# Rework of the hand-timed opening schedule: context-tile normalisation, its PSUM banks, and the split of the first Q weight

A Trainium2 kernel in Tile, reviewed for correctness before it was run.

## The reference

~~~python
import jax
import jax.numpy as jnp
from jax import lax
import numpy as np
D_MODEL = 2048
BATCH = 1
SEQ = 256
DEPTH = 2
GRID_W = 64
CTX_LEN = 256
EPS = 1e-6
NA_HEADS = 16
NA_HEAD_DIM = 128
NA_WIDTH = NA_HEADS * NA_HEAD_DIM
NA_KH = 8
NA_KW = 16
SSD_HEAD_DIM = 64
SSD_WIDTH = D_MODEL
SSD_HEADS = SSD_WIDTH // SSD_HEAD_DIM
SSD_GROUPS = 8
SSD_HPG = SSD_HEADS // SSD_GROUPS
SSD_STATE = 128
SSD_CONV = 5
SSD_CHUNK = 128
SSD_XBC = SSD_WIDTH + 2 * SSD_GROUPS * SSD_STATE
SC_WIDTH = D_MODEL
SC_CONV = 3
MIX_WIDTH = NA_WIDTH + SSD_WIDTH
COL_Q = 0
COL_GATE_A = COL_Q + NA_WIDTH
COL_Z = COL_GATE_A + NA_WIDTH
COL_K = COL_Z + SSD_WIDTH
COL_V = COL_K + NA_WIDTH
COL_XBC = COL_V + NA_WIDTH
COL_DT = COL_XBC + SSD_XBC
EVEN_IN = COL_DT + 2 * SSD_HEADS
ODD_IN = 4 * SC_WIDTH
N_EVEN = (DEPTH + 1) // 2
N_ODD = DEPTH // 2
kernel_name = 'hybrid_natten_ssd_shortconv_dit'
def rms_norm(x, g):
    xf = x.astype(jnp.float32)
    y = xf * lax.rsqrt(jnp.mean(xf * xf, axis=-1, keepdims=True) + EPS)
    return (y * g.astype(jnp.float32)).astype(x.dtype)
def adaln(cond, w, b):
    m = jax.nn.silu(cond) @ w + b
    return jnp.split(m, 3, axis=-1)
def modulate(h, shift, scale):
    return h * (1 + scale) + shift
def cols(p, start, width, base):
    return p[..., start - base:start - base + width]
def heads(t, n, d):
    return t.reshape(*t.shape[:2], n, d)
def dw_conv(x, w, b=None):
    k = w.shape[0]
    y = lax.conv_general_dilated(x, w[:, None, :], window_strides=(1,), padding=[(k // 2, k // 2)],
                                 dimension_numbers=('NWC', 'WIO', 'NWC'), feature_group_count=x.shape[-1])
    return y if b is None else y + b
def neighbourhood_attention(q, k, v, k_ctx, v_ctx, rpb):
    b, seq, nh, dh = q.shape
    rows = seq // GRID_W
    kh = min(NA_KH, rows)
    scale = dh ** -0.5
    qg = q.reshape(b, rows, GRID_W, nh, dh)
    kg = k.reshape(b, rows, GRID_W, nh, dh)
    vg = v.reshape(b, rows, GRID_W, nh, dh)
    col = jnp.arange(GRID_W)
    col_start = jnp.clip(col - NA_KW // 2, 0, GRID_W - NA_KW)
    in_win = (col[None, :] >= col_start[:, None]) & (col[None, :] < col_start[:, None] + NA_KW)
    mask = jnp.broadcast_to(in_win[:, None, :], (GRID_W, kh, GRID_W)).reshape(GRID_W, kh * GRID_W)
    dc_idx = jnp.clip(col[None, :] - col[:, None], -(NA_KW - 1), NA_KW - 1) + NA_KW - 1
    def row_block(r):
        rs = jnp.clip(r - kh // 2, 0, rows - kh)
        qr = lax.dynamic_index_in_dim(qg, r, axis=1, keepdims=False)
        kb = lax.dynamic_slice_in_dim(kg, rs, kh, axis=1).reshape(b, kh * GRID_W, nh, dh)
        vb = lax.dynamic_slice_in_dim(vg, rs, kh, axis=1).reshape(b, kh * GRID_W, nh, dh)
        dr_idx = rs + jnp.arange(kh) - r + NA_KH - 1
        bias = rpb[:, dr_idx[None, :, None], dc_idx[:, None, :]].reshape(nh, GRID_W, kh * GRID_W)
        s_lat = jnp.einsum('bqhd,bkhd->bhqk', qr, kb).astype(jnp.float32) * scale + bias.astype(jnp.float32)
        s_lat = jnp.where(mask, s_lat, -jnp.inf)
        s_ctx = jnp.einsum('bqhd,bkhd->bhqk', qr, k_ctx).astype(jnp.float32) * scale
        pr = jax.nn.softmax(jnp.concatenate([s_lat, s_ctx], axis=-1), axis=-1).astype(v.dtype)
        return (jnp.einsum('bhqk,bkhd->bqhd', pr[..., :kh * GRID_W], vb)
                + jnp.einsum('bhqk,bkhd->bqhd', pr[..., kh * GRID_W:], v_ctx))
    out = lax.map(row_block, jnp.arange(rows))
    return jnp.moveaxis(out, 0, 1).reshape(b, seq, nh, dh)
def context_attention(q, k, v):
    s = jnp.einsum('bqhd,bkhd->bhqk', q, k).astype(jnp.float32) * q.shape[-1] ** -0.5
    pr = jax.nn.softmax(s, axis=-1).astype(v.dtype)
    return jnp.einsum('bhqk,bkhd->bqhd', pr, v)
def ssd_scan(x, dt, a, bm, cm, h0):
    b, seq = x.shape[:2]
    nc = seq // SSD_CHUNK
    def chunks(t):
        return jnp.moveaxis(t.reshape(b, nc, SSD_CHUNK, *t.shape[2:]), 1, 0)
    tri = jnp.tril(jnp.ones((SSD_CHUNK, SSD_CHUNK), bool))[None, :, :, None, None]
    def step(h, inp):
        xc, dtc, bc, cc = inp
        cs = jnp.cumsum(dtc * a, axis=1)
        seg = cs[:, :, None] - cs[:, None, :]
        decay = jnp.exp(jnp.where(tri, seg, -jnp.inf))
        cb = jnp.einsum('bign,bjgn->bijg', cc, bc)
        w = cb[..., None] * decay * dtc[:, None]
        y = jnp.einsum('bijgr,bjgrp->bigrp', w, xc)
        y = y + jnp.einsum('bign,bgrpn->bigrp', cc, h) * jnp.exp(cs)[..., None]
        to_end = jnp.exp(cs[:, -1:] - cs) * dtc
        h = h * jnp.exp(cs[:, -1])[..., None, None] + jnp.einsum('bjgn,bjgr,bjgrp->bgrpn', bc, to_end, xc)
        return h, y
    h, ys = lax.scan(step, h0, (chunks(x), chunks(dt), chunks(bm), chunks(cm)))
    return jnp.moveaxis(ys, 0, 1).reshape(x.shape), h
def ssd_final_state(x, dt, a, bm):
    cs = jnp.cumsum(dt * a, axis=1)
    to_end = jnp.exp(cs[:, -1:] - cs) * dt
    return jnp.einsum('bjgn,bjgr,bjgrp->bgrpn', bm, to_end, x)
def _flip(t, rev):
    return jnp.flip(t, axis=1) if rev else t
def bidirectional_ssd(lat, con, a, want_ctx):
    xs, dt, bm, cm = lat
    xs_c, dt_c, bm_c, cm_c = con
    b = xs.shape[0]
    y = jnp.zeros_like(xs)
    yc = jnp.zeros_like(xs_c) if want_ctx else None
    for d in range(2):
        rev = d == 1
        if want_ctx:
            h0 = jnp.zeros((b, SSD_GROUPS, SSD_HPG, SSD_HEAD_DIM, SSD_STATE), jnp.float32)
            yc_d, hc = ssd_scan(_flip(xs_c, rev), _flip(dt_c[:, :, d], rev), a[d], _flip(bm_c, rev), _flip(cm_c, rev), h0)
            yc = yc + _flip(yc_d, rev)
        else:
            hc = ssd_final_state(_flip(xs_c, rev), _flip(dt_c[:, :, d], rev), a[d], _flip(bm_c, rev))
        y_d, _ = ssd_scan(_flip(xs, rev), _flip(dt[:, :, d], rev), a[d], _flip(bm, rev), _flip(cm, rev), hc)
        y = y + _flip(y_d, rev)
    return y, yc
def ssd_inputs(p, base, conv_w, conv_b, dt_bias):
    b, seq = p.shape[:2]
    gn = SSD_GROUPS * SSD_STATE
    xbc = jax.nn.silu(dw_conv(cols(p, COL_XBC, SSD_XBC, base), conv_w, conv_b)).astype(jnp.float32)
    xs = xbc[..., :SSD_WIDTH].reshape(b, seq, SSD_GROUPS, SSD_HPG, SSD_HEAD_DIM)
    bm = xbc[..., SSD_WIDTH:SSD_WIDTH + gn].reshape(b, seq, SSD_GROUPS, SSD_STATE)
    cm = xbc[..., SSD_WIDTH + gn:].reshape(b, seq, SSD_GROUPS, SSD_STATE)
    dt_raw = cols(p, COL_DT, 2 * SSD_HEADS, base).astype(jnp.float32).reshape(b, seq, 2, SSD_GROUPS, SSD_HPG)
    dt = jax.nn.softplus(dt_raw + dt_bias.astype(jnp.float32).reshape(2, SSD_GROUPS, SSD_HPG))
    return xs, dt, bm, cm
def gated_group_rmsnorm(y, z, g):
    b, seq = y.shape[:2]
    yz = (y.reshape(b, seq, SSD_WIDTH) * jax.nn.silu(z.astype(jnp.float32))).reshape(b, seq, SSD_GROUPS, -1)
    yz = yz * lax.rsqrt(jnp.mean(yz * yz, axis=-1, keepdims=True) + EPS)
    return (yz.reshape(b, seq, SSD_WIDTH) * g.astype(jnp.float32)).astype(z.dtype)
def na_ssd_mixer(h, hc, w_in, conv_w, conv_b, a_log, dt_bias, d_skip, ssm_norm_g,
                 q_norm_g, k_norm_g, rpb, w_out, update_ctx):
    b, seq, _ = h.shape
    p = h @ w_in
    base = 0 if update_ctx else COL_K
    pc = hc @ w_in[:, base:]
    q = rms_norm(heads(cols(p, COL_Q, NA_WIDTH, 0), NA_HEADS, NA_HEAD_DIM), q_norm_g)
    k = rms_norm(heads(cols(p, COL_K, NA_WIDTH, 0), NA_HEADS, NA_HEAD_DIM), k_norm_g)
    v = heads(cols(p, COL_V, NA_WIDTH, 0), NA_HEADS, NA_HEAD_DIM)
    kc = rms_norm(heads(cols(pc, COL_K, NA_WIDTH, base), NA_HEADS, NA_HEAD_DIM), k_norm_g)
    vc = heads(cols(pc, COL_V, NA_WIDTH, base), NA_HEADS, NA_HEAD_DIM)
    ya = neighbourhood_attention(q, k, v, kc, vc, rpb).reshape(b, seq, NA_WIDTH)
    ya = ya * jax.nn.silu(cols(p, COL_GATE_A, NA_WIDTH, 0))
    a = -jnp.exp(a_log.astype(jnp.float32)).reshape(2, SSD_GROUPS, SSD_HPG)
    d = d_skip.astype(jnp.float32).reshape(SSD_GROUPS, SSD_HPG)[..., None]
    lat = ssd_inputs(p, 0, conv_w, conv_b, dt_bias)
    con = ssd_inputs(pc, base, conv_w, conv_b, dt_bias)
    y_ssd, yc_ssd = bidirectional_ssd(lat, con, a, update_ctx)
    yb = gated_group_rmsnorm(y_ssd + d * lat[0], cols(p, COL_Z, SSD_WIDTH, 0), ssm_norm_g)
    out = jnp.concatenate([ya, yb], axis=-1) @ w_out
    out_c = None
    if update_ctx:
        n_ctx = hc.shape[1]
        qc = rms_norm(heads(cols(pc, COL_Q, NA_WIDTH, 0), NA_HEADS, NA_HEAD_DIM), q_norm_g)
        yac = context_attention(qc, kc, vc).reshape(b, n_ctx, NA_WIDTH) * jax.nn.silu(cols(pc, COL_GATE_A, NA_WIDTH, 0))
        ybc = gated_group_rmsnorm(yc_ssd + d * con[0], cols(pc, COL_Z, SSD_WIDTH, 0), ssm_norm_g)
        out_c = jnp.concatenate([yac, ybc], axis=-1) @ w_out
    return out, out_c
def short_conv_mixer(h, w_in, conv_w, w_out):
    p = h @ w_in
    bg, cg, hv, g = jnp.split(p, 4, axis=-1)
    y = bg * dw_conv(cg * hv, conv_w)
    return (jax.nn.silu(g) * y) @ w_out
def setup_inputs(seed: int = 0) -> dict:
    key = jax.random.key(seed)
    ks = jax.random.split(key, 21)
    nrm = jax.random.normal
    dt0 = jnp.exp(jax.random.uniform(ks[11], (N_EVEN, 2, SSD_HEADS), minval=float(np.log(1e-3)), maxval=float(np.log(1e-1))))
    return {
        'x': nrm(ks[0], (BATCH, SEQ, D_MODEL), jnp.float32),
        'c': nrm(ks[1], (BATCH, D_MODEL), jnp.float32),
        'ctx': nrm(ks[2], (BATCH, CTX_LEN, D_MODEL), jnp.float32),
        'c_ctx': nrm(ks[3], (D_MODEL,), jnp.float32),
        'ada_w': nrm(ks[4], (DEPTH, D_MODEL, 3 * D_MODEL), jnp.float32) * (0.5 * D_MODEL ** -0.5),
        'ada_b': nrm(ks[5], (DEPTH, 3 * D_MODEL), jnp.float32) * 0.02,
        'norm_g': 1.0 + 0.05 * nrm(ks[6], (DEPTH, D_MODEL), jnp.float32),
        'na_ssd_w_in': nrm(ks[7], (N_EVEN, D_MODEL, EVEN_IN), jnp.float32) * D_MODEL ** -0.5,
        'ssd_conv_w': nrm(ks[8], (N_EVEN, SSD_CONV, SSD_XBC), jnp.float32) * SSD_CONV ** -0.5,
        'ssd_conv_b': nrm(ks[9], (N_EVEN, SSD_XBC), jnp.float32) * 0.02,
        'ssd_a_log': jnp.log(jax.random.uniform(ks[10], (N_EVEN, 2, SSD_HEADS), minval=1.0, maxval=16.0)),
        'ssd_dt_bias': dt0 + jnp.log(-jnp.expm1(-dt0)),
        'ssd_d': 1.0 + 0.1 * nrm(ks[12], (N_EVEN, SSD_HEADS), jnp.float32),
        'ssd_norm_g': 1.0 + 0.05 * nrm(ks[13], (N_EVEN, SSD_WIDTH), jnp.float32),
        'q_norm_g': 1.0 + 0.05 * nrm(ks[14], (N_EVEN, NA_HEAD_DIM), jnp.float32),
        'k_norm_g': 1.0 + 0.05 * nrm(ks[15], (N_EVEN, NA_HEAD_DIM), jnp.float32),
        'na_rpb': nrm(ks[16], (N_EVEN, NA_HEADS, 2 * NA_KH - 1, 2 * NA_KW - 1), jnp.float32) * 0.1,
        'na_ssd_w_out': nrm(ks[17], (N_EVEN, MIX_WIDTH, D_MODEL), jnp.float32) * MIX_WIDTH ** -0.5,
        'sc_w_in': nrm(ks[18], (N_ODD, D_MODEL, ODD_IN), jnp.float32) * D_MODEL ** -0.5,
        'sc_conv_w': nrm(ks[19], (N_ODD, SC_CONV, SC_WIDTH), jnp.float32) * SC_CONV ** -0.5,
        'sc_w_out': nrm(ks[20], (N_ODD, SC_WIDTH, D_MODEL), jnp.float32) * SC_WIDTH ** -0.5,
    }
def reference(x, c, ctx, c_ctx, ada_w, ada_b, norm_g, na_ssd_w_in, ssd_conv_w, ssd_conv_b,
              ssd_a_log, ssd_dt_bias, ssd_d, ssd_norm_g, q_norm_g, k_norm_g, na_rpb,
              na_ssd_w_out, sc_w_in, sc_conv_w, sc_w_out):
    for i in range(DEPTH):
        update_ctx = any(j % 2 == 0 for j in range(i + 1, DEPTH))
        needs_ctx = (i % 2 == 0) or update_ctx
        shift, scale, gate = adaln(c, ada_w[i], ada_b[i])
        h = modulate(rms_norm(x, norm_g[i]), shift[:, None], scale[:, None])
        if needs_ctx:
            shift_c, scale_c, gate_c = adaln(c_ctx, ada_w[i], ada_b[i])
            hc = modulate(rms_norm(ctx, norm_g[i]), shift_c, scale_c)
        if i % 2 == 0:
            e = i // 2
            y, yc = na_ssd_mixer(h, hc, na_ssd_w_in[e], ssd_conv_w[e], ssd_conv_b[e], ssd_a_log[e],
                                 ssd_dt_bias[e], ssd_d[e], ssd_norm_g[e], q_norm_g[e], k_norm_g[e],
                                 na_rpb[e], na_ssd_w_out[e], update_ctx)
        else:
            o = i // 2
            y = short_conv_mixer(h, sc_w_in[o], sc_conv_w[o], sc_w_out[o])
            yc = short_conv_mixer(hc, sc_w_in[o], sc_conv_w[o], sc_w_out[o]) if update_ctx else None
        x = x + gate[:, None] * y
        if update_ctx:
            ctx = ctx + gate_c * yc
    return x
_drawn_inputs = setup_inputs
def setup_inputs(seed=0):
    import zlib
    import numpy as np
    out = dict(_drawn_inputs(seed))
    spreads = {}
    factors = {'ctx': 3.036,
     'ssd_conv_b': 8.0,
     'ssd_d': 7.602,
     'ssd_norm_g': 4.706,
     'q_norm_g': 8.0,
     'k_norm_g': 8.0,
     'na_rpb': 64.0}
    for name, (base, spread) in spreads.items():
        noise = np.random.default_rng([zlib.crc32(name.encode()), seed]).standard_normal(out[name].shape)
        drawn = base * np.exp(spread * noise) if base else spread * noise
        out[name] = jnp.asarray(drawn.astype(out[name].dtype))
    for name, factor in factors.items():
        out[name] = (out[name] * factor).astype(out[name].dtype)
    return out
~~~

## The kernel before

This version passed the check below.

Parts that the change does not touch are left out, as marked.

~~~python
from collections import defaultdict, deque
from contextlib import ExitStack
import concourse.bass as bass
import concourse.tile as tile
from concourse import mybir
from concourse._compat import with_exitstack
F32 = mybir.dt.float32
F32R = mybir.dt.float32r
AF = mybir.ActivationFunctionType
ALU = mybir.AluOpType
AX = mybir.AxisListType
D = 2048
KB = 16
EPS = 1e-6
COL_Q, COL_G, COL_Z, COL_K, COL_V, COL_X = 0, 2048, 4096, 6144, 8192, 10240
COL_B, COL_C, COL_DT = 12288, 13312, 14336
_off = {}
_n = 0
for _name, _w in (("c", 16), ("cc", 16), ("g0", 16), ("ab0", 48), ("g1", 16), ("ab1", 48), ("cw", 160), ("cb", 32),
                  ("sg", 16), ("qg", 1), ("kg", 1), ("scw", 48), ("dtb", 1), ("alog", 1), ("dcol", 16)):
    _off[_name] = (_n, _n + _w)
    _n += _w
NSMALL, NFIRST = _n, 96
# ... lines 24 to 28 left out
NCONST, CFIRST = _n, 162
class Plan:
    NAMES = {"PE": "PE", "DVE": "DVE", "Activation": "ACT", "Pool": "POOL", "SP": "SP"}
    RATE = 270.0
# ... lines 33 to 120 left out
def kernel_body(ctx: ExitStack, tc, x, cx, ada0, w0, adaT, w_in, w_out, sc_in, sc_out, rpb, small, const,
                       strict, rows, scr, out):
    nc = tc.nc
    PS = bass.MemoryType.PSUM
    sb = ctx.enter_context(tc.tile_pool(name="sb", bufs=1))
    pj = ctx.enter_context(tc.tile_pool(name="pj", bufs=1, space=PS))
    dr = ctx.enter_context(tc.tile_pool(name="dr", bufs=1, space=bass.MemoryType.DRAM))
    ctx.enter_context(tc.manual_schedule())
    V, S, G, T, DMA = nc.vector, nc.scalar, nc.gpsimd, nc.tensor, nc.sync
    DMA2 = nc.scalar
    plan = Plan()
    E = plan.add
    def st(shape, tag, dt=F32, name=None):
        return sb.tile(list(shape), dt, tag=tag, name=name or tag, bufs=1)
    def drt(shape, name):
        return dr.tile(list(shape), F32, name="dram_" + name)
    GEM = (range(0, 16), range(16, 48), range(48, 64))
    NTMP, NHALF, NRAW, NW = 9, 8, 5, 3
    free_t = [st([128, 512], f"tmp{k}") for k in range(NTMP)]
    free_h = [st([128, 256], f"half{k}") for k in range(NHALF)]
    free_b = [pj.tile([128, 512], F32, tag=f"bank{k}", name=f"bank{k}", bufs=1) for k in range(8)]
    free_r = [st([128, 1024], f"raw{k}") for k in range(NRAW)]
    places = [st([128, 2112], f"w{k}", F32R) for k in range(NW)]
    WH = [t[:, :1024] for t in places]
    WL = [t[:, 1024:2048] for t in places]
# ... lines 146 to 154 left out
    PT = [PTs[:, k] for k in range(2)]
# ... lines 156 to 169 left out
    def mm(o, l, r, start, stop):
        if start:
            bits[o.tensor.name] = o.shape[0] == 128 and o.shape[-1] == 512
        E(T.matmul(o, l, r, start=start, stop=stop, skip_group_check=True))
    def turn(o, i):
        k = i.shape[0]
        bits[o.tensor.name] = False
# ... lines 177 to 179 left out
    HOR = ((urgent, 4500.0), (side, 2500.0), (back, 1500.0))
# ... lines 181 to 305 left out
    W_ = lambda eng, *aps, nb=0: (eng, aps, nb)
# ... lines 307 to 311 left out
    P_ = lambda n: sm[:, _off[n][0]:_off[n][1]]
    C_ = lambda n: cs_[:, _coff[n][0]:_coff[n][1]]
    ident, strip, mask, mid, mhalf = C_("ident"), C_("strip"), C_("mask"), C_("mid"), C_("mhalf")
    U, ONES, L = strip[:, 0:128], strip[:, 128:256], strip[:, 256:384]
    loads, wq = deque(), deque()
    pos = dict(load=0, split=0, use=0)
    RAW, HL = {}, {}
    onload = {}
    later = deque()
    DOTS, WHOLE = (3, 4, 5, 6, 7), ()
# ... lines 322 to 324 left out
    ngem = [0]
    def issue():
        while (loads or later) and (free_r or (loads and callable(loads[0]))):
            if loads and loads[0] is None:
                if not gate[0]:
                    return
                loads.popleft()
                continue
            if loads and callable(loads[0]):
                loads.popleft()()
                continue
            if later and (not loads or (ngem[0] < loads[0][7] and len(RAW) - ngem[0] >= 5 - loads[0][7])):
                kind, key, w, r0, nb, c0, n = later.popleft()
                ngem[0] += 1
            elif loads:
                kind, key, w, r0, nb, c0, n, _ = loads.popleft()
            else:
                return
            raw = raw_()
            v = raw[:, :nb * n].rearrange("p (b c) -> p b c", b=nb)
            if w is ada0 or w is w0 or w is adaT:
                E(DMA.dma_start(raw, w[r0]))
            else:
                E(DMA.dma_start(v, w[r0:r0 + nb * 128, c0:c0 + n].rearrange("(b p) c -> p b c", p=128)))
            RAW[key] = (raw, v)
    nw = [0]
    room = [2]
    def weight(w, r0, nb, c0, n):
        loads.append(("w", nw[0], w, r0, nb, c0, n, room[0]))
        nw[0] += 1
    lows = deque()
    free_w, in_use = deque(range(NW)), deque()
    def place():
        in_use.append(free_w.popleft())
        return in_use[-1]
    def split():
        k = pos["split"]
        raw, v = RAW.pop(k)
        nb, n = v.shape[1], v.shape[2]
        w = place()
        if n == 64:
            while lows:
                low_part()
            W = WH[w].rearrange("p (b c) -> p b c", b=nb)
            E(S.copy(W[:, :, :64], v))
            E(V.tensor_tensor(out=W[:, :, 64:], in0=v, in1=W[:, :, :64].bitcast(F32), op=ALU.subtract))
            HL[k] = (W, None)
            pos["split"] += 1
            give_raw(raw)
            issue()
            return
        H, Lo = (places[w][:, 16:1040], places[w][:, 1040:2064]) if k in shifted else (WH[w], WL[w])
        H, Lo = (t[:, :nb * n].rearrange("p (b c) -> p b c", b=nb) for t in (H, Lo))
        if k >= nw[0] - 3:
            E(V.tensor_tensor(out=v, in0=v, in1=gate3[0].unsqueeze(1).to_broadcast([128, 2, 512]), op=ALU.mult))
        E(S.copy(H, v))
        lows.append((k, H, Lo, v, raw))
        pos["split"] += 1
    def low_part():
        k, H, Lo, v, raw = lows.popleft()
        E(V.tensor_tensor(out=Lo, in0=v, in1=H.bitcast(F32), op=ALU.subtract))
        HL[k] = (H, Lo)
        give_raw(raw)
        issue()
    def lows_try():
        while lows and not hold[0] and plan.ready([lows[0][1]]) <= max(plan.t["PE"], plan.t["DVE"]) + 200:
            low_part()
    def cast_half(b):
        if not b:
            place()
            pos["split"] += 1
        raw, v = RAW[0]
        E((S.copy, V.tensor_copy)[b](WH[0].rearrange("p (b c) -> p b c", b=2)[:, b], v[:, b]))
    def low_half0(b):
        raw, v = RAW[0]
        H, Lo = (w[0].rearrange("p (b c) -> p b c", b=2) for w in (WH, WL))
        E(V.tensor_tensor(out=Lo[:, b], in0=v[:, b], in1=H[:, b].bitcast(F32), op=ALU.subtract))
        if b:
            RAW.pop(0)
            give_raw(raw)
            issue()
    def splits_try():
        if hold[0] or static[0]:
            return
        lows_try()
        while free_w and pos["split"] in RAW:
            if plan.ready([RAW[pos["split"]][1]]) > max(plan.t["PE"], plan.t["ACT"]) + 300:
                return
            split()
            lows_try()
    def use(ahead=0):
        k = pos["use"] + ahead
        while pos["split"] <= k:
            while pos["split"] not in RAW:
                issue()
                if pos["split"] not in RAW:
                    force(lambda: pos["split"] in RAW, (urgent, side, back))
            split()
        while k not in HL:
            low_part()
        splits_try()
        return HL.pop(k)
    def used():
        pos["use"] += 1
        w = in_use.popleft()
        if w is not None:
            free_w.append(w)
        splits_try()
    def q_ada(j, *parts):
        for part in range(2):
            if parts and part not in parts:
                continue
            for q in range(4):
# ... lines 438 to 443 left out
    def q_proj(w, c0, nc_, rows=D):
        room[0] = 2 if w is w_in and c0 >= COL_K else 1
        nb = 1024 // nc_
        for r0 in range(0, rows, nb * 128):
            if w is w_in and (COL_G <= c0 < COL_K or COL_C <= c0 < COL_DT):
                shifted.add(nw[0])
            weight(w, r0, nb, c0, nc_)
    def give_raw(raw):
        if raw.tensor.name not in once_names and not (started[0] and raw.tensor.name in spare_names):
            free_r.append(raw)
    def later_loads():
        started[0] = True
# ... lines 456 to 460 left out
    CX = lambda a: COL_X + a * 512
    CK, CV, CQ, CG = (lambda a: COL_K + a * 512), (lambda a: COL_V + a * 512), (lambda a: a * 512), (lambda a: COL_G + a * 512)
# ... lines 463 to 485 left out
    NAMES = {j: "KVQXB" if j == 7 else "XVQBK" if j % 2 == 0 else "KVQBX" for j in range(1, 8)}
# ... lines 487 to 552 left out
    XS = {}
# ... lines 554 to 562 left out
    x_load(1)
    issue()
    bs1 = st([128, 16], "bs1")
    E(V.tensor_scalar(out=bs1, in0=P_("ab0")[:, 16:32], scalar1=1.0, scalar2=None, op0=ALU.add))
    xnT = [st([128, 512], ("Bl", "Cl")[kb] if kb < 2 else f"hL{kb}", name=f"xm{kb}") for kb in range(KB)]
    rx = st([128, 4], "rx")
    def square(t, q, act):
        xt, jk, o = XS[4 * t + q], tmp(), ssq[:, 4 * t + q:4 * t + q + 1]
        if act:
# ... lines 572 to 574 left out
        give(free_t, jk)
    def factor0(t):
        E(V.tensor_reduce(out=rx[:, t:t + 1], in_=ssq[:, 4 * t:4 * t + 4], axis=AX.X, op=ALU.add))
        rstd(rx[:, t:t + 1], rx[:, t:t + 1], D, EPS, 1)
    def scale_x(t, q):
        xt = XS[4 * t + q]
        if q % 2 == 0:
            E(S.mul(xt, xt, rx[:, t:t + 1]))
        else:
            E(V.tensor_scalar(out=xt, in0=xt, scalar1=rx[:, t:t + 1], scalar2=None, op0=ALU.mult))
    xcol = lambda t, kb: XS[4 * t + kb // 4][:, (kb % 4) * 128:(kb % 4) * 128 + 128]
    opened = {}
    def pair_turn(k2, c):
        ps = opened[k2, c] = bank()
        for k in range(2):
            for i in range(2):
                turn(ps[:, k * 256 + i * 128:k * 256 + (i + 1) * 128], xcol(2 * c + i, 2 * k2 + k))
    def pair_copy(k2, c, k):
        ps, o = opened[k2, c], slice(256 * c, 256 * c + 256)
        E((V.tensor_copy if k else S.copy)(xnT[2 * k2 + k][:, o], ps[:, 256 * k:256 * k + 256]))
        if k:
            give(free_b, opened.pop((k2, c)))
    hH, hL = [None] * KB, [None] * KB
    def mm_act(ps, actH, actL, H, Lo, first, last):
# ... lines 599 to 649 left out
    def part_gen(j, key, t, o, p):
        yield when(lambda: j == 0 or ("part", j - 1, key, t) in got)
        yield W_("ACT" if j == 0 else "DVE", p)
        if j == 0:
            E(S.copy(o, p))
        else:
            E(V.tensor_tensor(out=o, in0=o, in1=p, op=ALU.add))
# ... lines 657 to 664 left out
    def rows_out(col, dst, n=16):
        yield W_("PE", col, nb=1)
        ps = bank()
        turn(ps[:n, :128], col)
        yield W_("DVE", ps)
        E(V.tensor_copy(rowt[:n, :], ps[:n, :128]))
# ... lines 671 to 680 left out
    def dot(j, q, c):
        raw = RAW["dot", j, q][0]
        b, h = (q // 2, q % 2) if q < 4 else (2 + q % 2, q < 6)
        E(V.tensor_tensor_reduce(out=(csb, raw)[c], in0=raw, in1=full[c][:, h * 1024:h * 1024 + 1024], scale=1.0,
                                 scalar=0.0, op0=ALU.mult, op1=ALU.add, accum_out=part_[:, b, c, h:h + 1]))
        if c:
            RAW.pop(("dot", j, q))
            give_raw(raw)
            issue()
        if c and q == 3:
            k2 = slice(2 * j, 2 * j + 2)
            S_ = S0[:, k2, :]
            E(V.tensor_reduce(out=S_, in_=part_[:, 0:2], axis=AX.X, op=ALU.add))
            E(V.tensor_tensor(out=S_, in0=S_, in1=P_("ab0")[:, k2].unsqueeze(2).to_broadcast([128, 2, 2]), op=ALU.add))
        if c and q == (7 if j in WHOLE else 5):
            k2 = slice(2 * j, 2 * j + 2)
            A_ = A0[:, k2, :]
            if q == 7:
                E(V.tensor_reduce(out=A_, in_=part_[:, 2:4], axis=AX.X, op=ALU.add))
                E(V.tensor_tensor(out=A_, in0=A_, in1=bs1[:, k2].unsqueeze(2).to_broadcast([128, 2, 2]), op=ALU.add))
            else:
                E(V.tensor_tensor(out=A_, in0=A_, in1=part_[:, 2:4, :, 1], op=ALU.add))
            E(V.tensor_tensor(out=A_, in0=A_, in1=g0[:, k2].unsqueeze(2).to_broadcast([128, 2, 2]), op=ALU.mult))
    n_dot = [0]
    def gemv_gen():
        yield when(lambda: "dots" in got)
        for q, blocks in enumerate(GEM):
            for h in range(2):
                yield W_("SP", crow, csb)
                E(DMA.dma_start(csb, crow[0, h * 1024:(h + 1) * 1024].partition_broadcast(128)))
                for m in blocks:
                    yield when(lambda: ("gem", m, h) in RAW and (n_dot[0] < plan.t["PE"] / 9600.0 - 22 or plan.ready([RAW["gem", m, h][0]]) + 1500 <= plan.t["DVE"]))
                    yield W_("DVE", RAW["gem", m, h][0], csb)
                    raw, _ = RAW.pop(("gem", m, h))
                    ngem[0] -= 1
                    n_dot[0] += 1
                    E(V.tensor_tensor_reduce(out=raw, in0=raw, in1=csb, scale=1.0, scalar=0.0, op0=ALU.mult, op1=ALU.add,
                                             accum_out=gp[:, h, m:m + 1]))
                    give_raw(raw)
                    issue()
            yield W_("DVE", gp)
            p2 = lambda lo, n: (gp[:, 0, lo:lo + n], gp[:, 1, lo:lo + n])
# ... lines 723 to 746 left out
    def kv(j, key, t, HLo):
        ps, = [carry.pop(0)] if j == 7 and carry else banks(1)
        rows_(j, key, t, ps, HLo, j == 0 or key != "K" or t == 3, True)
        spawn(urgent, part_gen(j, key, t, pars[key][t], ps))
# ... lines 751 to 770 left out
    def ada_q(j, part, q):
        if q == 0:
            adab[j, part] = bank(False)
        ps = adab[j, part]
        raw, v = RAW.pop(("ada", j, part, q))
        for g in range(4):
            mm(ps[32 * g:32 * g + 32, :256], cpad[:, 4 * q + g, :], v[:, g, :], q == 0, q == (1 if j in DOTS else 3))
        give_raw(raw)
        issue()
    def ada_copy(j, part):
        ps = adab.pop((j, part))
        Rt = half()
        E(S.copy(Rt, ps[:, :256]))
        return j, part, ps, Rt
    def ada_sum(j, part):
# ... lines 786 to 788 left out
    def ada_turns(j, part, ps, Rt):
        for b in range(2):
            turn(ps[:, 256 + b * 128:384 + b * 128], Rt[:, b * 128:(b + 1) * 128])
        give(free_h, Rt)
    def ada_out(j, part, ps, Rt):
        k2 = slice(2 * j, 2 * j + 2)
        bc = lambda ap: ap.unsqueeze(2).to_broadcast([128, 2, 2])
        p2 = (A0, S0)[part][:, k2, :]
        E(V.tensor_reduce(out=p2, in_=ps[:, 256:].rearrange("p (b g c) -> p b c g", b=2, c=32)[:, :, 0:2, :],
# ... lines 798 to 813 left out
    def h_low(kb):
        hL[kb] = st([128, 512], f"hL{kb}", F32R, name=f"hL{kb}")
        E(V.tensor_tensor(out=hL[kb], in0=hfs[kb], in1=hH[kb].bitcast(F32), op=ALU.subtract))
        give(free_t, hfs.pop(kb))
    def cast(i):
        if pos["split"] <= i:
            assert pos["split"] == i and free_w and i in RAW, (i, pos, list(free_w), sorted(k for k in RAW if type(k) is int))
            split()
    def low(i):
        while lows and lows[0][0] <= i:
            low_part()
    carry = []
    restored, waiting = {}, {}
    AHEAD = {0: 3, 1: 4, 2: 5, 3: 6, 4: 7, 5: 13, 6: 14, 7: 15}
    REST = {1: (13, 14, 15), 6: (3, 4, 5, 6, 7)}
    REST.update({j: (3, 4, 5, 6, 7, 13, 14, 15) for j in (2, 3, 4, 5)})
    def restore(key, t, ps):
        assert bits[ps.tensor.name], ps.tensor.name
        E(S.copy(ps, pars[key][t]))
        restored[ps.tensor.name] = True
    def block(j):
# ... lines 835 to 843 left out
        for s_, i in ((0, w + 2), (4, w + 3), (8, w + 4), (10, w + 5), (13, w + 6)):
            pre[s_].append(lambda i=i: cast(i))
        for s_, (kb, k) in zip(hs, ((2 * n, 0), (2 * n, 1), (2 * n + 1, 0), (2 * n + 1, 1))):
            pre[s_].append(lambda kb=kb, k=k: h_act(kb, k))
# ... lines 848 to 854 left out
        D_ = lambda s_, *a: after[s_].append(lambda: dot(*a))
        L_ = lambda s_, i: after[s_].append(lambda: low(i))
# ... lines 857 to 875 left out
        for s_, (key, t) in enumerate(run_):
# ... lines 877 to 885 left out
            if key in "KVX":
                if not first:
                    ps = carry.pop(0)
                elif waiting.get((j, s_)) is not None:
                    ps, first = waiting.pop((j, s_)), False
                elif s_ in rest_:
                    ps, first = bank(True), False
# ... lines 893 to 913 left out
            out_s = s_ < 13 and ps is not None
            if out_s and restored.pop(ps.tensor.name, False):
                E(S.copy(pars[key][t], ps))
                give(free_b, ps)
                out_s = False
# ... lines 919 to 935 left out
    def first():
# ... lines 937 to 946 left out
        def opened_gate():
            gate[0] = True
            give(free_r, *more)
            issue()
        def high(kb, c):
            if hH[kb] is None:
                hH[kb] = st([128, 512], f"hH{kb}", F32R, name=f"hH{kb}")
            k = c.start // 256
            E(S.activation(hH[kb][:, c], xnT[kb][:, c], AF.Identity, scale=A0[:, kb, k:k + 1], bias=S0[:, kb, k:k + 1]))
        def rest(kb, c):
            hf = box["hf", kb, c.start] = tmp()
            k = c.start // 256
            E(V.tensor_scalar(out=hf[:, c], in0=xnT[kb][:, c], scalar1=A0[:, kb, k:k + 1], scalar2=S0[:, kb, k:k + 1],
                              op0=ALU.mult, op1=ALU.add))
        def lows_(kb, c):
            if hL[kb] is None:
                hL[kb] = st([128, 512], f"hL{kb}", F32R, name=f"hL{kb}")
            hf = box.pop(("hf", kb, c.start))
            E(V.tensor_tensor(out=hL[kb][:, c], in0=hf[:, c], in1=hH[kb][:, c].bitcast(F32), op=ALU.subtract))
            give(free_t, hf)
        def weights(k):
            HLo = use()
            box["w", k] = HLo
        def prod(key, t, k, term, ps, first_, last):
            H, Lo = box["w", key]
            tt = slice(t * 128, (t + 1) * 128)
            mm(ps, (hH, hL, hH)[term][k][:, tt], (H, H, Lo)[term][:, k], first_, last)
        def out_(key, t):
            ps = box.pop((key, t))
            E(S.copy(pars[key][t], ps))
            give(free_b, ps)
        def raw_turn(t):
            ps = box["x", t] = bank()
            for k in range(2):
                turn(ps[:, k * 128:k * 128 + 128], xcol(t, k))
        def raw_copy(t):
            for k in range(2):
                E(S.copy(xnT[k][:, t * 128:t * 128 + 128], box["x", t][:, k * 128:k * 128 + 128]))
        def r_turn(t):
            turn(box["x", t][:, 256:384], rx[:, t:t + 1].to_broadcast([128, 128]))
        def r_scale(t, k):
            ps = box["x", t]
            o = xnT[k][:, t * 128:t * 128 + 128]
            E(V.tensor_tensor(out=o, in0=o, in1=ps[:, 256:384], op=ALU.mult))
            if k:
                give(free_b, box.pop(("x", t)))
        lat = slice(0, 256)
        psQ = [bank(), bank()]
        w3 = "KVQ"
        for t, a, b in ((0, 5.2, 6.0), (0, 6.4, 6.65), (1, 8.0, 8.0), (1, 9.3, 9.6)):
            q = 0 if (t, a) in ((0, 5.2), (1, 8.0)) else 2
            at_(a, square, t, q, True)
            at_(b, square, t, q + 1, False)
        at_(0.0, warm, 6)
        at_(7.4, factor0, 0)
        at_(10.4, factor0, 1)
        for q, t in ((1, 8.81), (0, 8.85), (3, 9.2), (2, 10.1)):
            at_(t, scale_x, 0, q)
        for q, t in ((0, 11.3), (1, 11.3), (3, 11.8), (2, 12.0)):
            at_(t, scale_x, 1, q)
        def half_turn(k2, i):
            if not i:
                opened[k2, 0] = bank()
            for k in range(2):
                turn(opened[k2, 0][:, k * 256 + i * 128:k * 256 + (i + 1) * 128], xcol(i, 2 * k2 + k))
        for k2, t, t2 in ((0, 11.2, 12.45), (1, 11.4, 12.65), (2, 13.7, 13.9), (3, 14.15, 14.35), (4, 15.15, 15.35),
                          (5, 16.5, 16.7), (6, 17.5, 17.7), (7, 17.95, 18.15)):
            at_(t, half_turn, k2, 0)
            at_(t2, half_turn, k2, 1)
            at_(t2 + 0.25, pair_copy, k2, 0, 0)
            at_(t2 + 0.3, pair_copy, k2, 0, 1)
        for q, t in enumerate((10.6, 11.9, 13.2, 14.6)):
            at_(t, ada_q, 0, 0, q)
        for q, t in enumerate((15.7, 17.0, 18.4, 19.6)):
            at_(t, ada_q, 0, 1, q)
        at_(15.1, lambda: box.update(A=ada_copy(0, 0)))
        at_(16.25, lambda: ada_turns(*box["A"]))
        at_(16.6, lambda: ada_out(*box["A"]))
        at_(18.4, opened_gate)
# ... lines 1026 to 1032 left out
        for kb, a, d, l in ((0, 21.8, 21.75, 22.35), (1, 22.3, 23.3, 23.65)):
            at_(a, high, kb, lat)
            at_(d, rest, kb, lat)
            at_(l, lows_, kb, lat)
        at_(22.7, low_half0, 0)
        at_(23.8, low_half0, 1)
        def k_lat(k, term):
            for t in range(2):
                if k == 0 and term == 0:
                    box["K", t] = bank()
                H, Lo = (w[0].rearrange("p (b c) -> p b c", b=2) for w in (WH, WL))
                tt = slice(t * 128, (t + 1) * 128)
                mm(box["K", t], (hH, hL, hH)[term][k][:, tt], (H, H, Lo)[term][:, k], k == 0 and term == 0, k == 1 and term == 2)
        shift = -0.8
        for k, term, t in ((0, 0, 22.35), (0, 1, 22.8), (1, 0, 23.25), (0, 2, 23.7), (1, 1, 24.15), (1, 2, 24.6)):
            at_(t - shift, k_lat, k, term)
        def high_terms(key, t):
            ps = psQ[t] if key == "Q" else bank()
            box[key, t] = ps
            k_ = "KVQ".index(key)
            H = WH[k_].rearrange("p (b c) -> p b c", b=2)
            tt = slice(t * 128, (t + 1) * 128)
            for k in range(2):
                mm(ps, hH[k][:, tt], H[:, k], k == 0, False)
                mm(ps, hL[k][:, tt], H[:, k], False, False)
        def low_terms(key, t):
            k_ = "KVQ".index(key)
            Lo = WL[k_].rearrange("p (b c) -> p b c", b=2)
            tt = slice(t * 128, (t + 1) * 128)
            for k in range(2):
                mm(box[key, t], hH[k][:, tt], Lo[:, k], False, key != "Q" and k == 1)
            if key == "Q":
                box.pop((key, t))
        at_(23.2, cast, 1)
        at_(25.4, low, 1)
        for t in range(2):
            at_(25.1 + 0.9 * t, high_terms, "V", t)
            at_(26.9 + 0.45 * t, low_terms, "V", t)
        at_(24.25, square, 2, 0, True)
        at_(25.05, square, 2, 2, True)
        at_(24.65, square, 2, 1, False)
        at_(26.65, square, 2, 3, False)
        at_(27.4, factor0, 2)
        at_(26.0, cast, 2)
        at_(28.5, low, 2)
        for t in range(2):
            at_(27.8 + 0.9 * t, high_terms, "Q", t)
            at_(29.6 + 0.45 * t, low_terms, "Q", t)
        at_(27.05, out_, "K", 0)
        at_(27.6, square, 3, 0, True)
        at_(27.75, square, 3, 1, False)
        at_(28.5, square, 3, 2, True)
        at_(29.95, square, 3, 3, False)
        at_(28.05, raw_turn, 2)
        at_(28.41, raw_copy, 2)
        at_(31.45, raw_copy, 3)
        at_(28.06, r_turn, 2)
        at_(29.45, r_scale, 2, 0)
        at_(29.5, r_scale, 2, 1)
        at_(30.0, factor0, 3)
        at_(31.0, out_, "K", 1)
        at_(32.1, out_, "V", 0)
        at_(31.3, raw_turn, 3)
        at_(31.31, r_turn, 3)
        at_(32.1, r_scale, 3, 0)
        at_(32.15, r_scale, 3, 1)
        for t, t0 in ((2, 29.6), (3, 32.2)):
            c = slice(t * 128, t * 128 + 128)
            for k in range(2):
                at_(t0 + 0.45 * k, high, k, c)
                at_(t0 + 0.3 + 0.65 * k, rest, k, c)
                at_(t0 + 0.65 + 0.65 * k, lows_, k, c)
        def ctx_high(t, k):
            tt = slice(t * 128, (t + 1) * 128)
            for key in "KV":
                if k == 0:
                    box[key, t] = bank()
                for w in (WH, WL):
                    mm(box[key, t], hH[k][:, tt], w["KV".index(key)].rearrange("p (b c) -> p b c", b=2)[:, k],
                       k == 0 and w is WH, False)
        def ctx_low(t, k):
            tt = slice(t * 128, (t + 1) * 128)
            for key in "KV":
                mm(box[key, t], hL[k][:, tt], WH["KV".index(key)].rearrange("p (b c) -> p b c", b=2)[:, k], False, k == 1)
        def free_q():
            free_w.append(in_use[2])
            in_use[2] = None
        def free_kv():
            for k in range(3):
                HL.pop(k, None)
                pos["use"] += 1
                w = in_use.popleft()
                if w is not None:
                    free_w.append(w)
        at_(30.5, free_q)
        for t, t0 in ((2, 30.6), (3, 33.3)):
            for k in range(2):
                at_(t0 + 0.9 * k, ctx_high, t, k)
                at_(t0 + 1.8 + 0.46 * k, ctx_low, t, k)
        at_(36.0, free_kv)
        at_(33.1, cast, 3)
        at_(34.2, low, 3)
        at_(34.15, out_, "V", 1)
        at_(34.7, out_, "K", 2)
        at_(35.25, out_, "V", 2)
        at_(35.8, out_, "K", 3)
        at_(36.4, out_, "V", 3)
        at_(37.0, cast, 4)
        at_(38.0, low, 4)
        def x_tile(b):
            if b == 0:
                weights("X")
            H, Lo = box["w", "X"]
            ps = box["X", b] = bank()
            bb = slice(b * 128, (b + 1) * 128)
            for k in range(2):
                mm(ps, H[:, k, bb], hH[k], k == 0, False)
                mm(ps, H[:, k, bb], hL[k], False, False)
                mm(ps, Lo[:, k, bb], hH[k], False, k == 1)
            if b == 3:
                used()
        def b_tile(k):
            nonlocal psB0
            if k == 0:
                weights("B")
                psB0 = [bank(), bank()]
            H, Lo = box["w", "B"]
            for t in range(2):
                tt = slice(t * 128, (t + 1) * 128)
                mm(psB0[t], H[:, k, tt], hH[k], k == 0, False)
                mm(psB0[t], H[:, k, tt], hL[k], False, False)
                mm(psB0[t], Lo[:, k, tt], hH[k], False, False)
            if k == 1:
                used()
        for b, t in enumerate((36.05, 37.4, 40.85, 44.9)):
            at_(t, x_tile, b)
            at_(t + 1.45, out_, "X", b)
        for q, t in enumerate((35.2, 34.8, 35.7, 35.9)):
            at_(t if q % 2 else t, scale_x, 2, q)
        for q, t in enumerate((37.7, 36.4, 37.0, 39.3)):
# ... lines 1173 to 1188 left out
        for kb, t in ((2, (45.75, 46.35, 45.6, 46.0, 47.7, 48.1)), (3, (48.0, 48.6, 48.55, 49.0, 49.4, 49.8))):
            for k in range(2):
                c = slice(256 * k, 256 * k + 256)
                for f, t0 in zip((high, rest, lows_), (t[k], t[2 + k], t[4 + k])):
                    at_(t0, f, kb, c)
        at_(44.65, cast, 5)
        at_(46.45, low, 5)
        at_(46.95, cast, 6)
        at_(50.3, low, 6)
        def crow_turn():
            ps = box["crow"] = bank()
            turn(ps[:32, :128], csil)
        def crow_copy():
            ps = box.pop("crow")
            E(V.tensor_copy(rowt[:32, :], ps[:32, :128]))
            give(free_b, ps)
# ... lines 1205 to 1237 left out
    KT, KL = st([128, 4, 512], "KT", F32R), st([128, 4, 512], "KL", F32R)
    QT, QL = st([128, 4, 256], "QT", F32R), st([128, 4, 256], "QL", F32R)
# ... lines 1240 to 1252 left out
    def put_mix(i, o):
        if free_rows[0] > i % 16:
            yield W_("ACT", o)
            hl = st([128, 2, 256], f"hH{i}" if i < 16 else f"hL{i - 16}", F32R, name=f"mix{i}")
            E(S.copy(hl[:, 0], o))
            yield W_("DVE", hl[:, 0])
            E(V.tensor_tensor(out=hl[:, 1], in0=o, in1=hl[:, 0].bitcast(F32), op=ALU.subtract))
            mH[i] = hl
            give(free_h, o)
# ... lines 1262 to 1276 left out
    def first_v():
        for t in range(2):
            yield from turn_v(t)
        yield from turned_v(0)
    def kq_gen(key, a, ps, nt, stat, dst, low, banked):
        for t in range(nt):
            yield W_("ACT", ps[t])
# ... lines 1284 to 1291 left out
        def norm(t):
            kn = kns[t] = tmp()
            E(V.tensor_tensor(out=four(kn), in0=ps[t].rearrange("p (h d) -> p h d", h=4),
                              in1=stat[:, 4 * t:4 * t + 4].unsqueeze(2).to_broadcast([128, 4, 128]), op=ALU.mult))
            if banked:
                give(free_b, ps[t])
# ... lines 1298 to 1301 left out
        for hp in (0, 2):
            yield W_("PE", kns[0], kns[1], nb=1)
            pt = bank()
            for k in range(2):
                o = pt[:, k * 256:k * 256 + 256].rearrange("p (c r) -> p r c", r=4)
                for t in range(2):
                    turn(o[:, 2 * t:2 * t + 2, :], kns[t][:, (hp + k) * 128:(hp + k + 1) * 128])
            yield W_("ACT", pt)
            hh = slice(hp, hp + 2)
            if key == "K":
                if hp:
                    give(free_t, kns[0], kns[1])
                i = pt.rearrange("p (h k c) -> p h k c", h=2, k=2)
                dh_, dl_ = (x_[:, hh, :].rearrange("p h (k c) -> p h k c", k=4)[:, :, 0::3, :] for x_ in (dst, low))
                E(S.copy(dh_, i))
                yield W_("DVE", dst[:, hh, :])
                E(V.tensor_tensor(out=dl_, in0=i, in1=dh_.bitcast(F32), op=ALU.subtract))
            else:
                if hp:
                    give(free_t, kns[0], kns[1])
                i, dh_, dl_ = pt, dst[:, hh, :].rearrange("p h c -> p (h c)"), low[:, hh, :].rearrange("p h c -> p (h c)")
                E(S.mul(dh_, i, gqk))
                yield W_("DVE", dst[:, hh, :])
                E(V.scalar_tensor_tensor(out=dl_, in0=i, scalar=gqk, in1=dh_.bitcast(F32), op0=ALU.mult, op1=ALU.subtract))
            give(free_b, pt)
        for t in range(2, nt):
            yield W_("PE", kns[t], nb=1)
            pt = bank()
            for h in range(4):
                turn(pt[:, h * 128:(h + 1) * 128], kns[t][:, h * 128:(h + 1) * 128])
            o = slice(t * 128 - 128, t * 128)
            yield W_("ACT", pt)
            give(free_t, kns[t])
            E(S.copy(dst[:, :, o], four(pt)))
            yield W_("DVE", dst[:, :, o])
            E(V.tensor_tensor(out=low[:, :, o], in0=four(pt), in1=dst[:, :, o].bitcast(F32), op=ALU.subtract))
            give(free_b, pt)
        got.add((key, a))
    def v_gen(a, ps):
        yield when(lambda: not (attn[0] < 8 * a))
        for t in range(4):
            on_dve = a == 3 and t % 2
            yield W_("DVE" if on_dve else "ACT", ps[t])
            E(V.tensor_copy(Vt[:, t, :], ps[t]) if on_dve else S.copy(Vt[:, t, :], ps[t]))
            give(free_b, ps[t])
            if t == 1:
# ... lines 1348 to 1362 left out
    BLOCKS = ((1, 2, slice(0, 256)), (2, 3, slice(0, 256)), (0, 0, slice(0, 160)), (3, 1, slice(96, 256)))
    PHL, VHL = [], [st([128, 4, 128], f"V{k}", F32R) for k in "HL"]
    s4s = [st([128, 8], f"s4_{k}") for k in range(4)]
    def head_gen(a, h):
# ... lines 1367 to 1373 left out
        for o_, m_ in ((0, mask[:, 0:32]), (304, mid), (608, mask[:, 32:64])):
            n_ = m_.shape[-1]
            bv = bf[:, o_:o_ + 4 * n_].rearrange("p (c r) -> p c r", r=4)
            E(V.tensor_tensor(out=bv, in0=bv, in1=m_.unsqueeze(2).to_broadcast([128, n_, 4]), op=ALU.add))
        sps = {}
        span = lambda qt: slice(96 * qt, 96 * qt + 416)
# ... lines 1380 to 1406 left out
        def trans(qt):
            pt = bank()
            for kt in range(3 if qt == 0 else 4):
                i_ = sps[0][:, 384:512] if qt and kt == 0 else sps[qt][:, kt * 128:(kt + 1) * 128]
                turn(pt[:, kt * 128:(kt + 1) * 128], i_)
            if qt:
                give(free_t, *[sps[k] for k in range(2)])
# ... lines 1414 to 1441 left out
        PHL_ = PHL[0]
        PH, PL = PHL_[:, 0], PHL_[:, 1]
        for qt in range(2):
# ... lines 1445 to 1448 left out
            for o_, sl, n in hs_:
                E(S.copy(o_, of(pt, sl, n)))
            yield W_("DVE", *[o_ for o_, _, _ in hs_])
            for (o_, sl, n), (l_, _, _) in zip(hs_, ls_):
                E(V.tensor_tensor(out=l_, in0=of(pt, sl, n), in1=o_.bitcast(F32), op=ALU.subtract))
            give(free_b, pt)
        yield ("cap", 0, 0)
# ... lines 1456 to 1458 left out
        VH, VL = VHL
# ... lines 1460 to 1716 left out
    def group_gen(s, gi):
# ... lines 1718 to 1724 left out
        CB = tmp()
# ... lines 1726 to 1855 left out
    for k in range(2):
        W, _ = use()
# ... lines 1858 to 1983 left out
    def norm_gen():
# ... lines 1985 to 2012 left out
        def spread(t):
# ... lines 2014 to 2018 left out
            got.add(("r", t))
        def low(kb, tt):
            E(V.scalar_tensor_tensor(out=hls[kb][:, 1, tt], in0=late[kb][:, tt], scalar=S1[:, kb:kb + 1],
                                     in1=hls[kb][:, 0, tt].bitcast(F32), op0=ALU.add, op1=ALU.subtract))
            for t in range(2):
                if tt.start <= t * 128 < tt.stop:
                    got.add(("h1", kb, t))
        def high(kb, tt):
            if kb not in hls:
                hls[kb] = st([128, 2, 256], f"hL{kb}", F32R, name=f"h1_{kb}")
# ... lines 2029 to 2095 left out
    NTAIL, NSTOP = 13, 15
# ... lines 2097 to 2262 left out
    LAST = ((1, 0, 256), (0, 0, 512), (1, 256, 512))
# ... lines 2264 to 2317 left out
_INS = ['x', 'cx', 'ada0', 'w0', 'adaT', 'w_in', 'w_out', 'sc_in', 'sc_out', 'rpb', 'small', 'const', 'strict', 'rows', 'scr']
def kernel(**inputs):
# ... lines 2320 to 2370 left out
    for n in _INS:
        a = np.ascontiguousarray(arr[n])
        arrays[f"in_{n}"] = a
        args.append(nc.dram_tensor(f"in_{n}", a.shape, mybir.dt.from_np(a.dtype), kind="ExternalInput").ap())
    args.append(nc.dram_tensor("out_0", (256, D), F32, kind="ExternalOutput").ap())
# ... lines 2376 to 2380 left out
~~~

## The change

The opening of the first layer is re-timed so that TensorE reaches the context-tile products sooner, with the events now written as one table grouped by engine. The raw transposes and the transposed row factor of a context tile get separate PSUM banks, so the raw bank can be returned as soon as ScalarE has copied it and the factor can arrive later. The third weight (Q) is cast and its low part formed in two halves. Later events such as `cast 3`, `low 3`, `free_kv` and most of the K/V evacuations move earlier to match.

~~~diff
--- before.py
+++ after.py
@@ -376,9 +376,10 @@
         H, Lo = (places[w][:, 16:1040], places[w][:, 1040:2064]) if k in shifted else (WH[w], WL[w])
         H, Lo = (t[:, :nb * n].rearrange("p (b c) -> p b c", b=nb) for t in (H, Lo))
         if k >= nw[0] - 3:
             E(V.tensor_tensor(out=v, in0=v, in1=gate3[0].unsqueeze(1).to_broadcast([128, 2, 512]), op=ALU.mult))
-        E(S.copy(H, v))
+        for b in range(nb if k == 2 else 1):
+            E(S.copy(H[:, b], v[:, b]) if k == 2 else S.copy(H, v))
         lows.append((k, H, Lo, v, raw))
         pos["split"] += 1
     def low_part():
         k, H, Lo, v, raw = lows.popleft()
@@ -400,8 +401,17 @@
         H, Lo = (w[0].rearrange("p (b c) -> p b c", b=2) for w in (WH, WL))
         E(V.tensor_tensor(out=Lo[:, b], in0=v[:, b], in1=H[:, b].bitcast(F32), op=ALU.subtract))
         if b:
             RAW.pop(0)
+            give_raw(raw)
+            issue()
+    def low_half2(b):
+        k, H, Lo, v, raw = lows[0]
+        assert k == 2
+        E(V.tensor_tensor(out=Lo[:, b], in0=v[:, b], in1=H[:, b].bitcast(F32), op=ALU.subtract))
+        if b:
+            lows.popleft()
+            HL[k] = (H, Lo)
             give_raw(raw)
             issue()
     def splits_try():
         if hold[0] or static[0]:
@@ -981,16 +991,18 @@
                 turn(ps[:, k * 128:k * 128 + 128], xcol(t, k))
         def raw_copy(t):
             for k in range(2):
                 E(S.copy(xnT[k][:, t * 128:t * 128 + 128], box["x", t][:, k * 128:k * 128 + 128]))
+            give(free_b, box.pop(("x", t)))
         def r_turn(t):
-            turn(box["x", t][:, 256:384], rx[:, t:t + 1].to_broadcast([128, 128]))
+            ps = box["r", t] = bank()
+            turn(ps[:, :128], rx[:, t:t + 1].to_broadcast([128, 128]))
         def r_scale(t, k):
-            ps = box["x", t]
+            ps = box["r", t]
             o = xnT[k][:, t * 128:t * 128 + 128]
-            E(V.tensor_tensor(out=o, in0=o, in1=ps[:, 256:384], op=ALU.mult))
+            E(V.tensor_tensor(out=o, in0=o, in1=ps[:, :128], op=ALU.mult))
             if k:
-                give(free_b, box.pop(("x", t)))
+                give(free_b, box.pop(("r", t)))
         lat = slice(0, 256)
         psQ = [bank(), bank()]
         w3 = "KVQ"
         for t, a, b in ((0, 5.2, 6.0), (0, 6.4, 6.65), (1, 8.0, 8.0), (1, 9.3, 9.6)):
@@ -1062,47 +1074,8 @@
             for k in range(2):
                 mm(box[key, t], hH[k][:, tt], Lo[:, k], False, key != "Q" and k == 1)
             if key == "Q":
                 box.pop((key, t))
-        at_(23.2, cast, 1)
-        at_(25.4, low, 1)
-        for t in range(2):
-            at_(25.1 + 0.9 * t, high_terms, "V", t)
-            at_(26.9 + 0.45 * t, low_terms, "V", t)
-        at_(24.25, square, 2, 0, True)
-        at_(25.05, square, 2, 2, True)
-        at_(24.65, square, 2, 1, False)
-        at_(26.65, square, 2, 3, False)
-        at_(27.4, factor0, 2)
-        at_(26.0, cast, 2)
-        at_(28.5, low, 2)
-        for t in range(2):
-            at_(27.8 + 0.9 * t, high_terms, "Q", t)
-            at_(29.6 + 0.45 * t, low_terms, "Q", t)
-        at_(27.05, out_, "K", 0)
-        at_(27.6, square, 3, 0, True)
-        at_(27.75, square, 3, 1, False)
-        at_(28.5, square, 3, 2, True)
-        at_(29.95, square, 3, 3, False)
-        at_(28.05, raw_turn, 2)
-        at_(28.41, raw_copy, 2)
-        at_(31.45, raw_copy, 3)
-        at_(28.06, r_turn, 2)
-        at_(29.45, r_scale, 2, 0)
-        at_(29.5, r_scale, 2, 1)
-        at_(30.0, factor0, 3)
-        at_(31.0, out_, "K", 1)
-        at_(32.1, out_, "V", 0)
-        at_(31.3, raw_turn, 3)
-        at_(31.31, r_turn, 3)
-        at_(32.1, r_scale, 3, 0)
-        at_(32.15, r_scale, 3, 1)
-        for t, t0 in ((2, 29.6), (3, 32.2)):
-            c = slice(t * 128, t * 128 + 128)
-            for k in range(2):
-                at_(t0 + 0.45 * k, high, k, c)
-                at_(t0 + 0.3 + 0.65 * k, rest, k, c)
-                at_(t0 + 0.65 + 0.65 * k, lows_, k, c)
         def ctx_high(t, k):
             tt = slice(t * 128, (t + 1) * 128)
             for key in "KV":
                 if k == 0:
@@ -1123,21 +1096,33 @@
                 pos["use"] += 1
                 w = in_use.popleft()
                 if w is not None:
                     free_w.append(w)
+        ctx_t = [slice(t * 128, t * 128 + 128) for t in (2, 3)]
+        for t_, f, *a in (
+                (25.1, high_terms, "V", 0), (26.0, high_terms, "V", 1), (26.95, raw_turn, 2), (27.0, low_terms, "V", 0),
+                (27.45, low_terms, "V", 1), (27.9, high_terms, "Q", 0), (28.8, r_turn, 2), (28.81, high_terms, "Q", 1),
+                (29.7, low_terms, "Q", 0), (30.15, low_terms, "Q", 1), (29.65, raw_turn, 3), (30.6, ctx_high, 2, 0),
+                (30.3, r_turn, 3), (31.51, ctx_high, 2, 1), (32.4, ctx_low, 2, 0), (32.85, ctx_high, 3, 0),
+                (33.75, ctx_high, 3, 1), (34.65, ctx_low, 2, 1), (35.1, ctx_low, 3, 0), (35.55, ctx_low, 3, 1),
+                (23.2, cast, 1), (24.25, square, 2, 0, True), (25.05, square, 2, 2, True), (25.9, out_, "K", 0),
+                (26.0, cast, 2), (27.5, raw_copy, 2), (27.6, square, 3, 0, True), (28.9, high, 0, ctx_t[0]),
+                (28.95, high, 1, ctx_t[0]), (28.8, square, 3, 2, True), (30.5, out_, "K", 1), (32.1, cast, 3),
+                (32.2, out_, "V", 0), (30.4, raw_copy, 3), (31.9, high, 0, ctx_t[1]), (31.95, high, 1, ctx_t[1]),
+                (32.6, out_, "V", 1),
+                (24.65, square, 2, 1, False), (25.4, low, 1), (26.65, square, 2, 3, False), (27.4, factor0, 2),
+                (27.5, low_half2, 0), (28.0, low_half2, 1), (28.85, r_scale, 2, 0), (28.87, r_scale, 2, 1),
+                (28.5, square, 3, 1, False), (30.0, square, 3, 3, False), (30.45, factor0, 3), (31.0, rest, 0, ctx_t[0]),
+                (31.1, lows_, 0, ctx_t[0]), (30.55, r_scale, 3, 0), (30.56, r_scale, 3, 1), (31.8, rest, 1, ctx_t[0]),
+                (31.9, lows_, 1, ctx_t[0]), (32.0, rest, 0, ctx_t[1]), (32.1, lows_, 0, ctx_t[1]),
+                (32.2, rest, 1, ctx_t[1]), (32.3, lows_, 1, ctx_t[1]), (32.5, low, 3)):
+            at_(t_, f, *a)
         at_(30.5, free_q)
-        for t, t0 in ((2, 30.6), (3, 33.3)):
-            for k in range(2):
-                at_(t0 + 0.9 * k, ctx_high, t, k)
-                at_(t0 + 1.8 + 0.46 * k, ctx_low, t, k)
-        at_(36.0, free_kv)
-        at_(33.1, cast, 3)
-        at_(34.2, low, 3)
-        at_(34.15, out_, "V", 1)
+        at_(35.6, free_kv)
         at_(34.7, out_, "K", 2)
         at_(35.25, out_, "V", 2)
-        at_(35.8, out_, "K", 3)
-        at_(36.4, out_, "V", 3)
+        at_(35.7, out_, "K", 3)
+        at_(36.3, out_, "V", 3)
         at_(37.0, cast, 4)
         at_(38.0, low, 4)
         def x_tile(b):
             if b == 0:
~~~

## The check

The check is the build for the chip, then a run in the instruction-level simulator with its race detector on. The run must end, and the outputs must be finite and agree with the reference within bounds. The ways it can end:

A. it passes
B. a data race: two accesses to the same memory (SBUF, PSUM or DRAM) that nothing orders, a PSUM bank conflict among them
C. a semaphore race: a wait that different increments can meet, or an increment or clear that is not ordered with a wait and can change what the wait sees
D. deadlock or hang: instructions wait on each other for ever, whether the build finds the cycle, the simulator stops, or the run times out
E. NaN or inf turns up in an output or on the way
F. wrong values: finite, but they differ from the reference by more than the check allows
G. a read of memory that was never written or still holds another tile's data, or an access out of bounds
H. the build refuses the kernel: no space, an operand or instruction that the hardware rules do not allow, or a check of the builder such as low-precision accumulation
I. the chip stops the program with an error

## The review, before the run

The `at_` entries are registered out of time order, both before and after the change. `x_tile` at 36.05 is registered before `scale_x` at 35.2, for example. The closures must therefore run sorted by key. Tile orders a reader after a writer only if the writer was traced first, so each key pair has to respect its data dependency.

**PSUM banks.**
- `psQ` holds 2, and K0/K1 bring the count to 4.
- V0 makes 5, `out_ K 0` (25.9) makes 4, and V1 makes 5.
- `raw_turn 2` makes 6, its copy 5, `r_turn 2` 6, and `r_scale` 5.
- `raw_turn 3` (29.65) makes 6 and `r_turn 3` (30.3) makes 7.
- `raw_copy 3`, `out_ K 1` and `r_scale 3` bring it down to 4.
- `ctx_high 2` makes 6, the V0/V1 exits 4, and `ctx_high 3` 6.

The visible peak is 7 of 8, the same as before. The new `box["r", t]` is given back once, at `k == 1`, and `box["x", t]` once in `raw_copy`. The Trainium skill's page "PSUM — Partial Sum Buffer" makes simultaneous access to one bank and quadrant an error; Tile's tracked dependencies cover these accesses.

**Q weight halves.**
- `cast 2` (26.0) appends entry 2 after `low 1` (25.4) has removed entry 1, so `lows[0]` is 2 for both `low_half2` calls (27.5, 28.0).
- Both halves of `Lo` exist before `low_terms Q` (29.7).
- `H[:, b]` and `v[:, b]` are both [128, 512].

**Weight places.**
- Q is last read at 30.15, and `free_q` is at 30.5.
- `cast 3` (32.1) takes place 2.
- `ctx_low 3 1` (35.55) precedes `free_kv` (35.6), and `x_tile 0` follows at 36.05 with `HL[3]` set at 32.5.
- In the old schedule no visible raw buffer is returned between 32.1 and 33.1, so `3 in RAW` should hold as before.

**Context tile 2.**
- `square 2 3` 26.65, `factor0 2` 27.4, `raw_copy` 27.5, `r_turn` 28.8, `r_scale` 28.85/28.87, `high` 28.9/28.95. This order is correct.
- `rest`/`lows_` finish by 31.9, before `ctx_low 2 0` at 32.4.

**Context tile 3.**
- `square 3 3` 30.0.
- `r_turn 3` 30.3.
- `raw_copy 3` 30.4.
- `factor0 3` 30.45.
- `r_scale 3` 30.55/30.56.

Here the order is wrong. `r_turn(3)` runs `turn(ps[:, :128], rx[:, t:t + 1].to_broadcast([128, 128]))` on `rx[:, 3:4]`. Apart from omitted lines, the only writer of that column is `factor0(3)`, through `E(V.tensor_reduce(out=rx[:, t:t + 1], ...` and `rstd`, and it is traced afterwards. The old keys were 30.0 for the factor and 31.31 for the transpose, which was correct.

Tile sees a read followed by a write and protects only that order. It will not make the transpose wait for a value produced later in the trace. The tile `rx = st([128, 4], "rx")` already has its slot from columns 0 to 2, so the build has no reason to refuse it. Column 3 has never been written, and the simulator has filled it with NaN.

The transpose carries NaN into the bank. `r_scale(3)` multiplies it into `xnT[0]` and `xnT[1]` columns 384:512. `high`, `rest` and `lows_` pass it to `hH`/`hL`, and `ctx_high(3, ...)` to the last 128 context rows of K and V. Every query attends to the context, so the output would be NaN if the run got that far. This is deterministic.

No semaphore is written by hand here, and the other moved keys keep producer before consumer. The place deserving least trust is `(30.3, r_turn, 3)` against `(30.45, factor0, 3)`. The cause is an unwritten read, but with NaN fill it most likely shows as a non-finite value during the run. A report naming the uninitialised read is the close second.

Chances: A 7%, B 1%, C 1%, D 2%, E 47%, F 3%, G 35%, H 3%, I 1%.

Forecast: E

## The result

The version produced NaN or inf.

~~~text
NonfiniteError: bank4_86 has 16384 nan elements, 100%
~~~

## The repair

A later version passed the same check. Against the failing version:

~~~diff
--- before.py
+++ after.py
@@ -1105,19 +1105,19 @@
                 (30.3, r_turn, 3), (31.51, ctx_high, 2, 1), (32.4, ctx_low, 2, 0), (32.85, ctx_high, 3, 0),
                 (33.75, ctx_high, 3, 1), (34.65, ctx_low, 2, 1), (35.1, ctx_low, 3, 0), (35.55, ctx_low, 3, 1),
                 (23.2, cast, 1), (24.25, square, 2, 0, True), (25.05, square, 2, 2, True), (25.9, out_, "K", 0),
                 (26.0, cast, 2), (27.5, raw_copy, 2), (27.6, square, 3, 0, True), (28.9, high, 0, ctx_t[0]),
                 (28.95, high, 1, ctx_t[0]), (28.8, square, 3, 2, True), (30.5, out_, "K", 1), (32.1, cast, 3),
                 (32.2, out_, "V", 0), (30.4, raw_copy, 3), (31.9, high, 0, ctx_t[1]), (31.95, high, 1, ctx_t[1]),
                 (32.6, out_, "V", 1),
                 (24.65, square, 2, 1, False), (25.4, low, 1), (26.65, square, 2, 3, False), (27.4, factor0, 2),
                 (27.5, low_half2, 0), (28.0, low_half2, 1), (28.85, r_scale, 2, 0), (28.87, r_scale, 2, 1),
-                (28.5, square, 3, 1, False), (30.0, square, 3, 3, False), (30.45, factor0, 3), (31.0, rest, 0, ctx_t[0]),
+                (28.5, square, 3, 1, False), (30.0, square, 3, 3, False), (30.1, factor0, 3), (31.0, rest, 0, ctx_t[0]),
                 (31.1, lows_, 0, ctx_t[0]), (30.55, r_scale, 3, 0), (30.56, r_scale, 3, 1), (31.8, rest, 1, ctx_t[0]),
                 (31.9, lows_, 1, ctx_t[0]), (32.0, rest, 0, ctx_t[1]), (32.1, lows_, 0, ctx_t[1]),
                 (32.2, rest, 1, ctx_t[1]), (32.3, lows_, 1, ctx_t[1]), (32.5, low, 3)):
             at_(t_, f, *a)
         at_(30.5, free_q)
         at_(35.6, free_kv)
         at_(34.7, out_, "K", 2)
         at_(35.25, out_, "V", 2)
         at_(35.7, out_, "K", 3)
~~~

## Why

The fault is a pair of keys in the new event table. `(30.3, r_turn, 3)` places the transpose of the row factor before `(30.45, factor0, 3)`, which computes that factor.

`r_turn(3)` issues `turn(ps[:, :128], rx[:, t:t + 1].to_broadcast([128, 128]))` with `t` equal to 3, so it reads `rx[:, 3:4]`. In the printed code the only writer of that column is `factor0(3)`. It writes through `E(V.tensor_reduce(out=rx[:, t:t + 1], ...` and then `rstd(rx[:, t:t + 1], rx[:, t:t + 1], D, EPS, 1)`. The body of `at_` is left out. Entries are registered out of time order, so the key, not the place in the table, must decide the order of tracing.

The order around context tile 3 is:
- `square 3 3` at 30.0;
- `r_turn 3` at 30.3;
- `raw_copy 3` at 30.4;
- `factor0 3` at 30.45;
- `r_scale 3` at 30.55 and 30.56.

Before the change, `factor0 3` stood at 30.0 and `r_turn 3` at 31.31, so the producer came first.

When the read is traced before the write, the dependency tracking sees a write after a read. It makes the later write wait for the read and gives the read nothing to wait for. The tile `rx` has four columns and was already in use through `factor0` for tiles 0 to 2. The build therefore had an allocated tile and nothing to refuse.

Column 3 held the simulator's NaN fill. Broadcasting it to [128, 128] makes every input element of the transpose NaN, and the whole [128, 128] output is NaN. That output has 128 × 128 = 16384 elements, which is the count in `bank4_86 has 16384 nan elements, 100%`. The message names a bank, which fits the transpose's own result rather than the product that `r_scale(3)` writes into `xnT[0]` and `xnT[1]`.

The repair changes one key. `factor0 3` moves from 30.45 to 30.1, after `square 3 3` at 30.0, the latest of tile 3's four squares, and before `r_turn 3` at 30.3. The transpose is now traced after `rstd` has written the column, so it becomes an ordered read of real data. This cures the fault: the factor that reaches the context rows is the computed one. The later version passed the same check with this single difference.

Every other line of the hunk is unchanged. The separate factor bank, the early return of the raw bank, `low_half2` and the split cast of the Q weight all stay in the passing version, so none of them was the fault.

The evidence does not show how the number in `bank4_86` maps to an event. The tie to `r_turn(3)` rests on the element count, the order of the keys and the one-key repair.

## On a chip

The fault would do harm on a chip too. The transpose would take whatever bytes lay in `rx[:, 3:4]`, and the first two 128-wide feature blocks of the last 128 context rows would be scaled by them, giving wrong K and V unless those bytes happened to equal the factor, with no error to be expected. This rests on the code's order of events; no chip run is shown.

## The review in hindsight

The review named the cause and the letter. The deciding step was to list the keys of context tile 3 one by one and compare the writer of `rx[:, 3:4]` with its reader: "`r_turn 3` 30.3" before "`factor0 3` 30.45", against 31.31 and 30.0 in the old schedule. Doing the same for tile 2 first (`factor0 2` 27.4, `r_turn` 28.8) gave the correct order to compare with.

It also gave the right reason why the build would not object: `rx` already had its slot from earlier columns, and a read traced before its write is not made to wait. The choice of E over G was narrow, 47% to 35%, and rested on the NaN fill showing up as a value; the tool reported NaN in a PSUM bank, with the transpose's element count. The bank counts and weight places it marked safe are consistent with the repaired version, which kept them and passed.

## What to carry to other kernels

When a hand-timed schedule is re-keyed, list for each buffer the key of every writer and every reader, down to the column, and check that each producer still has the smaller key. Automatic dependency tracking follows the order of tracing: a read placed before its write is treated as legitimate, and only the write is held back. In a small tile whose columns are filled one at a time, check this column by column. Compare the element count in a NaN report with the shapes of the candidate instructions; here 16384 is one [128, 128] transpose.
